# A change to a kernel

A Trainium2 kernel in raw Bass. Each change is traced through the code before it is run; then its result is given, and at the end why.

## The inputs

From the reference program:

~~~python
D_MODEL = 1024
BATCH = 1
SEQ = 512
DEPTH = 1
D_MIX = D_MODEL
HEAD_SIZE = 64
RWKV_DIM = D_MIX // 2
RWKV_HEADS = RWKV_DIM // HEAD_SIZE
POOL_DIM = D_MIX - RWKV_DIM
POOL_WINDOWS = (2, 4, 8, 16)
POOL_GROUPS = len(POOL_WINDOWS)
POOL_GROUP_DIM = POOL_DIM // POOL_GROUPS
DECAY_LORA = max(32, int(round(1.8 * D_MODEL ** 0.5 / 32)) * 32)
AAA_LORA = max(32, int(round(1.8 * D_MODEL ** 0.5 / 32)) * 32)
GATE_LORA = max(32, int(round(0.6 * D_MODEL ** 0.8 / 32)) * 32)
N_DIR = 2
RWKV_IN = 3 * RWKV_DIM + N_DIR * DECAY_LORA + N_DIR * AAA_LORA + GATE_LORA
D_IN = RWKV_IN + POOL_DIM
RWKV_SPLITS = (RWKV_DIM, 2 * RWKV_DIM, 3 * RWKV_DIM,
               3 * RWKV_DIM + N_DIR * DECAY_LORA,
               3 * RWKV_DIM + N_DIR * DECAY_LORA + N_DIR * AAA_LORA)
GN_EPS = 64e-5
RMS_EPS = 1e-5
N_KEYS = 128
N_EXPERTS = N_KEYS * N_KEYS
PEER_HEADS = 8
PEER_TOPK = 16
PEER_QDIM = 256
PEER_KHALF = PEER_QDIM // 2
PEER_BLOCK = 128
CHUNK = 64
N_PREV_CHUNKS = 8
def setup_inputs(seed=0):
    out = dict(first_inputs(seed))
    for name, value in second_inputs(seed + 1).items():
        if name != "x":
            out[name + "_2"] = value
    return out
def setup_inputs(seed=0):
    import zlib
    import numpy as np
    out = dict(_drawn_inputs(seed))
    spreads = {}
    factors = {'k_k': 3.299,
     'ln_x_w': 3.224,
     'ln_x_b': 3.119,
     'n1_g_2': 5.155,
     'n2_g_2': 5.327,
     'rel_bias_2': 4.732,
     'n3_g_2': 7.283,
     'nf_g_2': 2.781}
    for name, (base, spread) in spreads.items():
        noise = np.random.default_rng([zlib.crc32(name.encode()), seed]).standard_normal(out[name].shape)
        drawn = base * np.exp(spread * noise) if base else spread * noise
        out[name] = __import__('jax').numpy.asarray(drawn.astype(out[name].dtype))
    for name, factor in factors.items():
        out[name] = (out[name] * factor).astype(out[name].dtype)
    return out
~~~

## The kernel

This version passes the check below. Parts that the changes do not touch are left out, as marked.

~~~python
import numpy as np
from contextlib import ExitStack
import concourse.bass as bass
from concourse import mybir
F32 = mybir.dt.float32
F32R = mybir.dt.float32r
U32 = mybir.dt.uint32
ALU = mybir.AluOpType
ACT = mybir.ActivationFunctionType
AX = mybir.AxisListType
P = 128
T = 512
TT = T // P
D = 1024
KD = D // P
HEAD = 64
PAIRS = 4
CHUNK = 64
NCHUNK = T // CHUNK
SUB = 16
DECAY = float(np.exp(-0.5))
# ... lines 22 to 42 left out
V_AT, _at = {}, 0
for _name, _n in VECTORS:
    V_AT[_name] = (_at, _n)
    _at += _n
# ... lines 47 to 53 stand in the diff
    C_AT[_name] = (_at, _n)
    _at += _n
N_CONST = _at
class Signals:
# ... lines 58 to 74 left out
    def wait(self, back=0):
# ... lines 76 to 82 left out
def bcast(ap, axis, n):
    dims = [list(x) for x in ap.ap]
    dims.insert(axis, [0, n])
    return bass.AP(ap.tensor, ap.offset, dims)
# ... lines 87 to 93 left out
class Norm:
    def __init__(self, nc, ctx, tag, x, weight, ones, eps, normed=None, sq=None, arrive=(), width=T):
        def sb(name, *dims):
            return ctx.enter_context(nc.sbuf_tensor(f"{tag}_{name}", [P, *dims], F32))
# ... lines 98 to 113 left out
def gemm(nc, tag, w, kt, operands, nblocks, evacuation, norm=None, early=None, following=None, width=T, slots=SLOT):
    with ExitStack() as ctx:
        signal = Signals(nc, ctx)
        raw = ctx.enter_context(nc.sbuf_tensor(f"{tag}_w", [P, slots, kt, P], F32))
        w_hi = ctx.enter_context(nc.sbuf_tensor(f"{tag}_w_hi", [P, slots, kt, P], F32R))
        w_lo = ctx.enter_context(nc.sbuf_tensor(f"{tag}_w_lo", [P, slots, kt, P], F32R))
# ... lines 120 to 124 left out
        ev.out, ev.done, ev.free, ev.own, ev.half = out, signal(f"{tag}_products"), signal(f"{tag}_banks_free"), signal(
            f"{tag}_own"), signal(f"{tag}_half")
        done = ev.done
        size = 2 if kt <= 8 else 6
        ready = early.n if early else 0
# ... lines 130 to 189 left out
        def _(pe):
            def products(i, b, first_turn=False):
# ... lines 192 to 199 left out
                for k in range(kt):
# ... lines 201 to 209 left out
                    high, low = (early.hi[:, k], early.lo[:, k]) if at_hand else (w_hi[:, s, k], w_lo[:, s, k])
# ... lines 211 to 274 left out
        def _(dve):
            def low(n, count):
# ... lines 277 to 338 left out
    def scalar(self, nc, act, i, b):
        pass
# ... lines 341 to 343 left out
    def vector(self, nc, dve, i, b):
        nc.vector.tensor_tensor(self.dst(i * RING + b), self.out[:, b], self.factor, ALU.mult).then_inc(self.free, 1)
# ... lines 346 to 348 left out
    def vector(self, nc, dve, i, b):
        xb = at_block(self.x, i * RING + b)
        nc.vector.scalar_tensor_tensor(out=xb, in0=self.out[:, b], scalar=float(self.scale), in1=xb,
                                       op0=ALU.mult, op1=ALU.add).then_inc(self.free, 1)
class Swiglu(Evacuation):
    def __init__(self, hi, lo, silu, product, scale):
        self.hi, self.lo, self.silu, self.product, self.factor = hi, lo, silu, product, scale
    def scalar(self, nc, act, i, b):
        if b % 2 == 0:
            act.wait_ge(self.free, RING * i + (RING + b + 1))
            silu = self.silu[:, b // 2]
            nc.scalar.activation(silu, silu, ACT.Silu).then_inc(self.half, 1)
    def vector(self, nc, dve, i, b):
        n, j = i * (RING // 2) + b // 2, b // 2
        if b % 2 == 0:
            nc.vector.tensor_tensor(self.silu[:, j], self.out[:, b], self.factor, ALU.mult).then_inc(self.free, 1)
        else:
            product = self.product[:, j]
            dve.wait_ge(self.half, n + 1)
            nc.vector.tensor_tensor(product, self.out[:, b], self.silu[:, j], ALU.mult).then_inc(self.free, 1)
            dve.wait_ge(self.free, RING * i + (RING + b + 1))
            nc.vector.tensor_tensor(product, product, self.factor, ALU.mult).then_inc(self.own, 1)
            dve.wait_ge(self.own, n * 3 + 1)
            hi = at_block(self.hi, n)
            nc.vector.tensor_copy(hi, product).then_inc(self.own, 1)
            dve.wait_ge(self.own, n * 3 + 2)
            nc.vector.tensor_tensor(at_block(self.lo, n), product, hi.bitcast(F32), ALU.subtract).then_inc(self.own, 1)
            dve.wait_ge(self.own, n * 3 + 3)
# ... lines 377 to 379 left out
    def scalar(self, nc, act, i, b):
        if b % 2 == 0:
            n = i * (RING // 2) + b // 2
            for first in (C_GA, C_GB):
                g = at_block(self.pr, n + first)
                ins = nc.scalar.activation(g, g, ACT.Sigmoid)
            ins.then_inc(self.half, 1)
    def vector(self, nc, dve, i, b):
        if b % 2:
            n = i * (RING // 2) + b // 2
            dve.wait_ge(self.half, n + 1)
            ga, gb = at_block(self.pr, n + C_GA), at_block(self.pr, n + C_GB)
            nc.vector.tensor_tensor(ga, self.out[:, b - 1], ga, ALU.mult)
            nc.vector.tensor_tensor(gb, self.out[:, b], gb, ALU.mult).then_inc(self.free, 2)
            dve.wait_ge(self.free, RING * i + (RING + b + 1))
            nc.vector.tensor_tensor(at_block(self.m, n), ga, gb, ALU.add)
def ffn_out_and_norm(nc, w, a_hi, a_lo, x, scale, weight, consts, eps, store, early):
    with ExitStack() as ctx:
        signal = Signals(nc, ctx)
        def sb(name, *shape, dt=F32):
            return ctx.enter_context(nc.sbuf_tensor(name, [P, *shape], dt))
# ... lines 401 to 542 left out
def front(nc, io, x, x_in, const_sb, consts, vec, ar, bk, v, w_end, saved):
    gate_dram, bonus_dram, pool_dram = (s.rearrange("p (a t) -> p a t", a=PAIRS) for s in saved)
    w, weight = io["w_in"], vec("norm1")
    with ExitStack() as ctx:
        signal = Signals(nc, ctx)
        def sb(name, *shape, dt=F32):
            return ctx.enter_context(nc.sbuf_tensor(name, [P, *shape], dt))
        L = T + 2 * PAD
# ... lines 551 to 553 left out
        K, kk, R = sb("k_blocks", PAIRS, T), sb("kk", PAIRS, T), sb("r_blocks", PAIRS, T)
# ... lines 555 to 563 left out
        up, pool_w = v[:, 0:2].rearrange("p a t -> p (a t)").rearrange("p (a n) -> p a n", a=2), v[:, 3].rearrange("p (g n) -> p g n", g=4)
# ... lines 565 to 580 left out
        rested, half_shifted, shifted, own = map(signal, ("rested", "half_shifted", "shifted", "front_own"))
# ... lines 582 to 651 left out
        def _(pe):
# ... lines 653 to 682 left out
                nc.tensor.matmul(bank[rows], consts("heads")[:, 48:80], kk_sq[:, i % 2], start=True, stop=True
                                 ).then_inc(kk_summed, 1)
            def spread_kk():
# ... lines 686 to 690 left out
                for i in range(PAIRS):
                    rows = slice(32 * i, 32 * i + 32)
                    nc.tensor.matmul(za[:, i // 2, i % 2], sel[rows, :], inv[rows, :], start=True, stop=True).then_inc(kk_spread, 1)
            def lora_products(i):
# ... lines 695 to 704 left out
                for d in range(2):
                    rows = slice(HEAD * d, HEAD * d + HEAD)
# ... lines 707 to 858 left out
        def _(dve):
            a = nc.vector
            o = Own(dve, own)
            def low(n):
# ... lines 863 to 909 left out
            def behind(i):
                dve.wait_ge(keys_scaled, 2 * i + 2)
                a.tensor_tensor(K[:, i], bk[:, 0, 1, i], bk[:, 1, 1, i], ALU.add).then_inc(kds, 1)
                for d in range(2):
# ... lines 914 to 918 left out
                    a.tensor_tensor(bk[:, d, 1, i], bk[:, d, 1, i], cum[:, d], ALU.mult).then_inc(operands, 1)
# ... lines 920 to 945 left out
            def bonus(i):
                dve.wait_ge(bonus_sums, i + 1)
                dve.wait_ge(shifted, made(B_V + i))
                a.tensor_tensor(K[:, i], two_bank("bonus", i), v[:, i], ALU.mult).then_inc(bonuses, 1)
# ... lines 950 to 1013 left out
class OutFirst:
    def __init__(self, nc, ctx, w, pool_src):
        def sb(name, *shape, dt=F32):
            return ctx.enter_context(nc.sbuf_tensor(name, [P, *shape], dt))
# ... lines 1018 to 1023 left out
def recurrence(nc, ar, bk, v, w_end, consts, o, line, lines, first):
    with ExitStack() as ctx:
        signal = Signals(nc, ctx)
        def sb(name, *shape):
# ... lines 1028 to 1044 stand in the diff
        pool_in = [signal(f"pool_again_in{j}") for j in range(2)]
# ... lines 1046 to 1061 stand in the diff
            for i in TURNS:
                for name, ahead, chunks in steps:
                    if i + ahead in chunks:
                        n += 1
                        at[name, i + ahead] = n
            return at
        PE_AT, DVE_AT, ACT_AT = counts(PE_STEPS), counts(DVE_STEPS), counts(ACT_STEPS)
        block = ctx.enter_context(nc.Block())
        def inside(c):
            return 0 <= c < NCHUNK
        def token(c, d):
            return c if d == 0 else NCHUNK - 1 - c
        def at(c, d):
# ... lines 1075 to 1082 stand in the diff
        @block.sync
        def _(sp):
            W = line.shape[1]
            sp.dma_start(bass.AP(lines.tensor, 0, [[P * W, 8], [W, P], [1, W]]),
# ... lines 1087 to 1094 left out
        @block.gpsimd
        def _(gp):
            def place_v(c):
# ... lines 1098 to 1108 stand in the diff
                nc.gpsimd.tensor_copy(first.pool_hi[:, j], first.pool[:, j % 2]).then_inc(pool_rounded, 1)
                gp.wait_ge(pool_rounded, j + 1)
                nc.gpsimd.tensor_tensor(first.pool_lo[:, j], first.pool[:, j % 2], first.pool_hi[:, j].bitcast(F32), ALU.subtract
                                        ).then_inc(pool_parted, 1)
                gp.wait_ge(pool_parted, j + 1)
            def split_unit(u):
                gp.wait_ge(units_in[u], 16)
                nc.gpsimd.tensor_copy(first.w_hi[:, u], first.raw[:, u]).then_inc(w_rounded, 1)
                gp.wait_ge(w_rounded, u + 1)
                nc.gpsimd.tensor_tensor(first.w_lo[:, u], first.raw[:, u], first.w_hi[:, u].bitcast(F32), ALU.subtract).then_inc(w_parted, 1)
# ... lines 1119 to 1139 stand in the diff
                if (name, c) in DVE_AT:
                    pe.wait_ge(by_dve[d], DVE_AT[name, c])
            def scalar(name, c, d):
                if (name, c) in ACT_AT:
                    pe.wait_ge(by_act[d], ACT_AT[name, c])
            def product(out, lhs, rhs, start=True, stop=True):
                return nc.tensor.matmul(out, lhs, rhs, start=start, stop=stop)
            tiles = [(p, h, own, halves[1 - h]) for p in range(PAIRS) for h, own in enumerate(halves)]
            for i in TURNS:
                c, n = i + 1, i + 2
                A, D, Q, C = four(i)
# ... lines 1151 to 1257 stand in the diff
                        for p in range(PAIRS):
# ... lines 1259 to 1278 stand in the diff
            def ready(name, c, d):
# ... lines 1280 to 1286 stand in the diff
                        ready("DD", c, d)
                        copy(pair[:, d, :, 0:3:2], C[:, d]).then_inc(by_act[d], 1)
                    if c < TURNED:
                        for d in both:
# ... lines 1291 to 1306 stand in the diff
                        ready("KG", c, d)
                        copy(KG[:, d], Q[:, d, :, 0]).then_inc(by_act[d], 1)
                    for d in both:
                        ready("D8", c, d)
                        copy(pair[:, d, :, 0], C[:, d, :, 0]).then_inc(by_act[d], 1)
# ... lines 1312 to 1317 stand in the diff
                dve.wait_ge(pe_done[d], PE_AT[name, c])
            def made(name, c, d):
                dve.wait_ge(by_dve[d], DVE_AT[name, c])
            def mask(m):
                return bcast(consts(m), 1, PAIRS)
            t = nc.vector.tensor_tensor
# ... lines 1324 to 1339 stand in the diff
                        t(pair[:, d, :, 1], A[:, d, :, 0], RB[:, d, :, 0], ALU.add).then_inc(by_dve[d], 1)
                if inside(i):
# ... lines 1342 to 1347 stand in the diff
                if inside(c):
                    for d in both:
                        ready("R4", c, d)
                        made("R3", c, d)
# ... lines 1352 to 1373 stand in the diff
                        ends = bcast(w_end[:, d, token(i, d), :], 2, HEAD)
                        if i > 0:
                            t(S[c % 2][:, d], Q[:, d, :, 1], S[i % 2][:, d], ALU.add).then_inc(by_dve[d], 1)
                            made("St", i, d)
                            t(S[c % 2][:, d], S[c % 2][:, d], ends, ALU.mult).then_inc(by_dve[d], 1)
                        else:
                            t(S[1][:, d], Q[:, d, :, 1], ends, ALU.mult).then_inc(by_dve[d], 1)
                if inside(i):
                    for d in both:
                        ready("O", i, d)
                        if i > 0:
# ... lines 1385 to 1394 stand in the diff
        def sb(name, *shape, dt=F32):
            return ctx.enter_context(nc.sbuf_tensor(name, [P, *shape], dt))
        c, sq, inv, epst = sb("centred", PAIRS, T), sb("centred_sq", PAIRS, T), sb("head_inverse", T), sb("gn_eps", 1)
# ... lines 1398 to 1410 left out
        unit_of = {unit: u for u, unit in enumerate(OUT_UNITS)}
# ... lines 1412 to 1422 left out
        def _(gp):
            for p in range(PAIRS):
                if p == 0:
                    gp.wait_ge(loaded[0], 16)
                gp.wait_ge(shifted, p + 1)
                nc.gpsimd.tensor_tensor(bonus[:, p], bonus[:, p], gate[:, p], ALU.mult).then_inc(folded, 1)
        @block.tensor
        def _(pe):
            def mean(p):
# ... lines 1432 to 1434 left out
                nc.tensor.matmul(gn[:, p % 2], consts("heads"), o[:, 0, p], start=True, stop=True).then_inc(means, 1)
            def variance(p):
                pe.wait_ge(squares, p + 1)
                pe.wait_ge(centred, PAIRS - 1)
                rows = slice(32 * p, 32 * p + 32)
                nc.tensor.matmul(gn[rows, 0], consts("heads")[:, 48:80], sq[:, p], start=True, stop=True).then_inc(variances, 1)
            def spread_out(p):
# ... lines 1442 to 1445 left out
                rows = slice(32 * p, 32 * p + 32)
                nc.tensor.matmul(gn[:, (p + 1) % 2], sel[rows, :], inv[rows, :], start=True, stop=True).then_inc(spread, 1)
# ... lines 1448 to 1483 left out
        def _(act):
            def high(u):
# ... lines 1486 to 1488 left out
                nc.scalar.copy(w_hi[:, s], raw[:, s]).then_inc(rounded, 1)
# ... lines 1490 to 1492 left out
            def high_y(p):
                act.wait_ge(y_made, p + 1)
                nc.scalar.copy(hi[:, p], c[:, p]).then_inc(y_hi, 1)
# ... lines 1496 to 1515 left out
        def _(dve):
            a = nc.vector
            def low(u):
# ... lines 1519 to 1598 left out
    for at in range(SLOTS):
# ... lines 1600 to 1637 left out
def experts(nc, w, x, weight, keys, consts, uv_tab, norm_after, ffn_in, ffn_out, ffn_weight, next_w, kept):
    with ExitStack() as ctx:
        signal = Signals(nc, ctx)
        def sb(name, *shape, dt=F32):
            return ctx.enter_context(nc.sbuf_tensor(name, [P, *shape], dt))
# ... lines 1643 to 1701 left out
        scored0, copied0, scored, copied, routed, shifted, exped, own = map(signal, (
            "first_scores", "first_copied", "scores_ready", "scores_copied", "tile_routed", "gate_shifted",
            "gate_exped", "route_own"))
# ... lines 1705 to 1730 left out
        def unit_source(j):
            _, table, block, first, count = UNITS1[j]
            rows = (ffn_in, ffn_out)[table][block * P:(block + 1) * P, first * P:(first + count) * P]
# ... lines 1734 to 2474 left out
def mixer_in(nc, w, x, weight, consts, pr, rope_tables, lines, early, following):
    S_USE, T_USE = bank_table()
    s_users = list(S_USE)
    with ExitStack() as ctx:
        signal = Signals(nc, ctx)
        def sb(name, *shape, dt=F32):
            return ctx.enter_context(nc.sbuf_tensor(f"mix_{name}", [P, *shape], dt))
# ... lines 2482 to 2509 left out
        best, masked, toe_made = map(signal, ("index_best", "mask_made", "bias_made"))
# ... lines 2511 to 2545 left out
        def _(pe):
# ... lines 2547 to 2614 left out
            def weigh(u):
# ... lines 2616 to 2621 left out
                for j in range(t + 1):
                    for hh in range(2):
                        rows = slice(HEAD * hh, HEAD * hh + HEAD)
# ... lines 2625 to 2724 left out
        def _(dve):
            a = nc.vector
            def low(n):
# ... lines 2728 to 2859 left out
        signal = Signals(nc, ctx)
# ... lines 2861 to 2869 left out
def ahead_tensors(nc, ctx, tag, n):
    return [ctx.enter_context(nc.sbuf_tensor(f"{tag}_{name}", [P, n, P], dt)) for name, dt in (("w", F32), ("hi", F32R), ("lo", F32R))]
def swiglu_ffn(nc, tag, x, weight, consts, w_in, w_out, early=None, following=None, final=None):
    with ExitStack() as ctx:
        ahead = Ahead(*ahead_tensors(nc, ctx, f"{tag}_ahead", 6), w_out, 6)
        a = parts(nc, ctx, f"{tag}_a", KF)
        with ExitStack() as inner:
            norm = Norm(nc, inner, f"{tag}_norm", x, weight, consts("ones"), RMS_EPS2)
            silu = inner.enter_context(nc.sbuf_tensor(f"{tag}_silu", [P, 2, T], F32))
            product = inner.enter_context(nc.sbuf_tensor(f"{tag}_product", [P, 2, T], F32))
# ... lines 2880 to 2886 left out
def build(nc, io):
# ... lines 2888 to 2890 left out
    lines = nc.dram_tensor("bias_lines", [8 * P, line.shape[1]], F32).ap()
    saved = [nc.dram_tensor(f"{n}_kept", [P, PAIRS * T], F32).ap() for n in ("gate", "bonus", "pool")]
    x_in = io["x"].rearrange("p (k t) -> p k t", k=KD)
    with ExitStack() as whole:
        const_sb = whole.enter_context(nc.sbuf_tensor("const_sb", [P, N_CONST], F32))
        vec_sb = whole.enter_context(nc.sbuf_tensor("vec_sb", [P, N_VEC], F32))
        def consts(name):
            at, n = C_AT[name]
            return const_sb[:, at:at + n]
# ... lines 2900 to 2904 left out
        with ExitStack() as s1:
            ar = s1.enter_context(nc.sbuf_tensor("ar", [P, 2, 2, PAIRS, T], F32))
            with ExitStack() as early:
                bk = early.enter_context(nc.sbuf_tensor("bk", [P, 2, 2, PAIRS, T], F32))
# ... lines 2909 to 2925 left out
        with ExitStack() as s3:
            def sb(name, shape, dt=F32):
                return s3.enter_context(nc.sbuf_tensor(name, shape, dt))
# ... lines 2929 to 2941 left out
def _shape_constants():
    n = np.arange(P)
    head, tok = n // HEAD, n % HEAD
    same = head[:, None] == head[None, :]
    c = np.arange(HEAD)
    near = (tok[:, None] // SUB) == (c[None, :] // SUB)
    low, up = tok[:, None] > c[None, :], tok[:, None] < c[None, :]
    swap = np.zeros((P, P))
# ... lines 2950 to 2953 left out
        elif j < 16:
            swap[i - 8, i] = 1
    parts = {
# ... lines 2957 to 2965 stand in the diff
    }
    consts = np.concatenate([np.asarray(parts[k], np.float32) for k, _ in CONSTS], axis=1)
    t = np.arange(T)
    inv = [1.0 / (np.minimum(t + w // 2, T) - np.maximum(t - w // 2, 0)) for w in WINDOWS]
    edges = np.concatenate([np.concatenate([i[:PAD], i[T - PAD:]]) for i in inv])
    inv_counts = np.broadcast_to(edges.astype(np.float32)[None, :], (P, 4 * 2 * PAD))
    spread = np.zeros((P, P), np.float32)
# ... lines 2973 to 2975 left out
    freq = np.power(np.float32(500000.0), -np.arange(0, 16, 2, dtype=np.float32) / np.float32(16))
    ang = (t.astype(np.float32)[:, None] * freq[None, :]).astype(np.float32)
    cos, sin = np.cos(ang).T, np.sin(ang).T
    table = np.zeros((P, 2, T), np.float32)
    table[:, 0] = 1
    for h in range(2):
        for half, sign in ((0, -1), (1, 1)):
            rows = slice(HEAD * h + 8 * half, HEAD * h + 8 * half + 8)
            table[rows, 0] = cos
            table[rows, 1] = sign * sin
    return consts, np.ascontiguousarray(inv_counts), spread, table.reshape(P, 2 * T)
def _blocks(w):
    k, n = w.shape
    return np.ascontiguousarray(w.reshape(k // P, P, n // P, P).transpose(2, 1, 0, 3).reshape(n, k))
def _channels(a):
    return a.reshape(-1, P).T
def _widen(w, n):
    return np.concatenate([w, np.zeros((w.shape[0], n - w.shape[1]), w.dtype)], axis=1)
# ... lines 2994 to 2996 left out
    consts, inv_counts, spread, rope = _shape_constants()
# ... lines 2998 to 3045 left out
~~~

## The check

Each version is built for the chip and then run in the instruction-level simulator with its race detector on. The run must end, and the outputs must be finite and agree with the reference within bounds. A version can fail by a data race, a semaphore race, a deadlock, NaN or inf, wrong values, a read of memory that it has not written, or a refusal by the build. The simulator fills memory that was never written with NaN and refuses most reads of bytes that still belong to an earlier tile. The race detector takes semaphore waits and drains, with what follows from them, as order. Queue order serves between TensorE's matmuls and transposes, except in the row-tile case below; on another engine it does not order a compute instruction's write after an earlier compute instruction's read, whatever the distance. It also counts as data races, when nothing orders them, two engines on one PSUM bank and 32-partition quadrant, reads included; two matmuls from different row tiles of one tiling mode into one bank and quadrant; and two Pool instructions in which different Q7 cores both read or both write the same 16 partitions, the cores being counted from each operand's start partition. A wait on an engine's compute instruction covers its earlier compute instructions. Most reads of SBUF or PSUM bytes last written under another tensor's name are refused, padding included.

## Change 1, to the kernel above

~~~diff
--- before.py
+++ after.py
@@ -47,7 +47,7 @@
 N_VEC = _at
 CONSTS = [("ident", 128), ("ones", 128), ("heads", 128), ("swap", 128),
           ("low_near", 64), ("low_far", 64), ("up_near", 64), ("up_far", 64),
-          ("heads_up0", 128), ("heads_up1", 128), ("low_incl", 64), ("up_incl", 64), ("eye", 64),
+          ("past0", 128), ("past1", 128), ("eye", 64),
           ("reset", 512), ("slot", 16)]
 C_AT, _at = {}, 0
 for _name, _n in CONSTS:
@@ -1028,17 +1028,18 @@
             return ctx.enter_context(nc.sbuf_tensor(name, [P, 2, *shape, HEAD], F32))
         near, far, pair = sb("near", PAIRS), sb("far", PAIRS), sb("near_pair", PAIRS, 3)
         RB, RF = sb("RB", PAIRS, 2), sb("RF", PAIRS)
-        L, PP = sb("L", 2, PAIRS), [sb(f"PP{n}", 2, PAIRS) for n in range(3)]
+        LB, LP = sb("LB", PAIRS), [sb(f"LP{n}", 2, PAIRS, 2) for n in range(3)]
         X, X1, NT, KG = sb("X", PAIRS), sb("X1", PAIRS, 2), sb("NT", PAIRS), sb("KG", PAIRS)
         S = [sb(f"S{n}", PAIRS) for n in range(2)]
         TB = [sb(f"TB{n}", PAIRS, 2) for n in range(2)]
-        YV = [sb(f"YV{n}", PAIRS, 2) for n in range(2)]
+        YV = sb("YV", PAIRS, 2)
         banks = ctx.enter_context(nc.psum_tensor("rec_banks", [P, 2, 4, PAIRS, 2, HEAD], F32))
         pe_done = [signal(f"rec_products{d}") for d in range(2)]
         by_dve = [signal(f"rec_by_vector{d}") for d in range(2)]
         by_act = [signal(f"rec_by_scalar{d}") for d in range(2)]
         v_placed = [signal(f"rec_v_placed{d}") for d in range(2)]
         identity_added = [signal(f"rec_identity_added{d}") for d in range(2)]
+        masked = [signal(f"rec_masked{d}") for d in range(2)]
         spread = signal("bias_spread")
         pool_rounded, pool_parted, w_rounded, w_parted = map(signal, (
             "pool_again_rounded", "pool_again_parted", "first_units_rounded", "first_units_parted"))
@@ -1046,16 +1047,15 @@
         units_in = [signal(f"first_unit_in{u}") for u in range(OUT_RING)]
         LAST, TURNED = NCHUNK - 1, NCHUNK // 2
         EVERY, AFTER_FIRST, BUT_LAST = range(NCHUNK), range(1, NCHUNK), range(LAST)
-        PE_STEPS = (("DD", 1, EVERY), ("X", 0, AFTER_FIRST), ("V", 1, range(TURNED)), ("E", 1, EVERY), ("B", 1, EVERY), ("D4", 1, EVERY),
-                    ("K", 1, EVERY), ("X1", 0, EVERY), ("R3", 1, EVERY), ("KG", 1, EVERY), ("Y1", 0, EVERY), ("D8", 1, EVERY),
-                    ("Y2", 0, EVERY), ("R4", 1, EVERY), ("Lb", 2, EVERY), ("Y3", 0, EVERY), ("N", 1, EVERY), ("L", 2, EVERY),
-                    ("S", 0, BUT_LAST), ("O", 0, EVERY))
-        DVE_STEPS = (("X", 0, AFTER_FIRST), ("E", 1, EVERY), ("R3", 1, EVERY), ("Y1", 0, EVERY), ("Y2", 0, EVERY), ("R4", 1, EVERY),
-                     ("near", 2, EVERY), ("Y3", 0, EVERY), ("far", 2, EVERY), ("L", 2, EVERY), ("St", 0, range(1, LAST)), ("S", 0, BUT_LAST),
-                     ("O", 0, EVERY),
-                     ("PP", 2, EVERY))
-        ACT_STEPS = (("DD", 1, EVERY), ("V", 1, range(TURNED)), ("D4", 1, EVERY), ("TB", 1, EVERY), ("X1", 0, EVERY), ("KG", 1, EVERY),
-                     ("D8", 1, EVERY), ("N", 1, EVERY))
+        PE_STEPS = (("DD", 1, EVERY), ("V", 1, range(TURNED)), ("E", 1, EVERY), ("X", 0, AFTER_FIRST), ("K", 1, EVERY), ("B", 1, EVERY),
+                    ("D4", 1, EVERY), ("X1", 0, EVERY), ("D1", 0, AFTER_FIRST), ("R3", 1, EVERY), ("KG", 1, EVERY), ("Y1", 0, EVERY),
+                    ("D8", 1, EVERY), ("near", 2, EVERY), ("Y2", 0, EVERY), ("R4", 1, EVERY), ("LB", 2, EVERY), ("Y3", 0, EVERY),
+                    ("N", 1, EVERY), ("LP", 2, EVERY), ("S", 0, BUT_LAST), ("O", 0, EVERY))
+        DVE_STEPS = (("E", 1, EVERY), ("X", 0, AFTER_FIRST), ("R3", 1, EVERY), ("Y1", 0, EVERY), ("near", 2, EVERY), ("Y2", 0, EVERY),
+                     ("R4", 1, EVERY), ("LB", 2, EVERY), ("Y3", 0, EVERY), ("far", 2, EVERY), ("St", 0, range(1, LAST)), ("S", 0, BUT_LAST),
+                     ("O", 0, EVERY))
+        ACT_STEPS = (("DD", 1, EVERY), ("V", 1, range(TURNED)), ("RB", 1, EVERY), ("TB", 1, EVERY), ("D4", 1, EVERY), ("X1", 0, EVERY),
+                     ("KG", 1, EVERY), ("D8", 1, EVERY), ("N", 1, EVERY), ("LP", 2, EVERY))
         TURNS = range(-2, NCHUNK)
         def counts(steps):
             at, n = {}, 0
@@ -1075,8 +1075,8 @@
             return slice(token(c, d) * CHUNK, (token(c, d) + 1) * CHUNK)
         def four(i):
             return [banks[:, :, b] for b in (1, 3, 2 * (i % 2), 2 - 2 * (i % 2))]
-        def head_banks(i, d, plane):
-            return banks[:, d, 1 - i % 2:3 - i % 2, :, plane]
+        def head_bank(i, d, h):
+            return banks[:, d, 1 - i % 2 + h]
         both = (0, 1)
         halves = (slice(0, HEAD), slice(HEAD, P))
         eye = consts("eye")
@@ -1098,11 +1098,11 @@
                 for d in both:
                     turned_by, chunk = (d, c) if c < TURNED else (1 - d, LAST - c)
                     gp.wait_ge(by_act[turned_by], ACT_AT["V", chunk])
-                    if c >= 2:
-                        gp.wait_ge(pe_done[d], PE_AT["O", c - 2])
+                    if c >= 1:
+                        gp.wait_ge(pe_done[d], PE_AT["O", c - 1])
                     for h in both:
                         rows = halves[1 - h]
-                        nc.gpsimd.tensor_copy(YV[c % 2][rows, d, :, h], v[rows, :, at(c, d)]).then_inc(v_placed[d], 1)
+                        nc.gpsimd.tensor_copy(YV[rows, d, :, h], v[rows, :, at(c, d)]).then_inc(v_placed[d], 1)
                         gp.wait_ge(v_placed[d], 2 * c + h + 1)
             def split_pool(j):
                 gp.wait_ge(pool_in[j % 2], 16 * (j // 2 + 1))
@@ -1119,21 +1119,28 @@
                 gp.wait_ge(w_parted, u + 1)
             def add_identity(c):
                 for d in both:
-                    gp.wait_ge(by_dve[d], DVE_AT["L", c])
+                    gp.wait_ge(by_dve[d], DVE_AT["LB", c])
                     if c > 0:
                         gp.wait_ge(by_dve[d], DVE_AT["R4", c - 1])
-                    for h, own in enumerate(halves):
-                        nc.gpsimd.tensor_tensor(pair[own, d, :, 1], L[own, d, h], bcast(consts("eye")[own], 1, PAIRS), ALU.add
-                                                ).then_inc(identity_added[d], 1)
-            add_identity(0)
-            for c in EVERY:
-                if c < LAST:
-                    add_identity(c + 1)
-                place_v(c)
-                if c < PAIRS:
-                    split_pool(c)
-                else:
-                    split_unit(c - PAIRS)
+                    nc.gpsimd.tensor_tensor(pair[:, d, :, 1], LB[:, d], bcast(consts("eye"), 1, PAIRS), ALU.add
+                                            ).then_inc(identity_added[d], 1)
+            def mask_past(c):
+                for d in both:
+                    gp.wait_ge(by_act[d], ACT_AT["LP", c])
+                    past = LP[c % 3][:, d].rearrange("p h a b n -> p (h a) (b n)")
+                    nc.gpsimd.tensor_tensor(past, past, bcast(consts(f"past{d}"), 1, 2 * PAIRS), ALU.mult).then_inc(masked[d], 1)
+            for c in range(NCHUNK + 1):
+                if c < NCHUNK:
+                    add_identity(c)
+                    mask_past(c)
+                if c > 0:
+                    for d in both:
+                        gp.wait_ge(masked[d], min(c + 1, NCHUNK))
+                    place_v(c - 1)
+                    if c <= PAIRS:
+                        split_pool(c - 1)
+                    else:
+                        split_unit(c - 1 - PAIRS)
         @block.tensor
         def _(pe):
             def vector(name, c, d):
@@ -1151,107 +1158,135 @@
                 if inside(c):
                     for d in both:
                         vector("far", c, d)
-                        vector("L", c, d)
+                        vector("LB", c, d)
                         vector("St" if i > 1 else "S", i - 1, d)
                         for p, h, own, _ in tiles:
-                            product(C[own, d, p, 0], L[own, d, h, p], near[own, d, p])
+                            product(C[own, d, p, 0], LB[own, d, p], near[own, d, p])
+                    for d in both:
+                        if c < TURNED:
+                            scalar("LP", c, d)
+                        for p, h, own, other in tiles:
+                            mm = product(C[own, d, p, 1], near[own, d, p], LB[own, d, p])
+                            if c < TURNED:
+                                side = product(Q[other, d, p, 0], v[own, p, at(c, d)], eye[own])
+                        mm.then_inc(pe_done[d], 1)
+                        if c < TURNED:
+                            side.then_inc(pe_done[d], 1)
+                for d in both:
+                    if inside(c):
+                        pe.wait_ge(identity_added[d], c + 1)
+                        scalar("LP", c, d)
+                        scalar("DD", c, d)
+                        scalar("V", c, d)
+                    if inside(i) and i > 0:
+                        vector("S", i - 1, d)
+                        vector("O", i - 1, d)
+                    for p, h, own, other in tiles:
+                        if inside(c):
+                            mm = product(A[own, d, p], pair[own, d, p, 0], pair[own, d, p, 1:3])
+                        if inside(i) and i > 0:
+                            met = product(D[other, d, p, 0], ar[own, d, 0, p, at(i, d)], S[i % 2][own, d, p])
+                        if inside(c):
+                            side = product(Q[other, d, p, h], bk[own, d, 1, p, at(c, d)], eye[own])
+                    if inside(c):
+                        mm.then_inc(pe_done[d], 1)
+                    if inside(i) and i > 0:
+                        met.then_inc(pe_done[d], 1)
+                    if inside(c):
+                        side.then_inc(pe_done[d], 1)
+                if inside(c):
+                    for d in both:
+                        pe.wait_ge(pe_done[d], PE_AT["K", c])
                         for p, h, own, _ in tiles:
-                            mm = product(C[own, d, p, 1], near[own, d, p], L[own, d, h, p])
+                            mm = product(Q[own, d, p, h], bk[own, d, 0, p, at(c, d)], eye[own])
                         mm.then_inc(pe_done[d], 1)
+                for d in both:
+                    if inside(i):
+                        scalar("KG", i, d)
+                        vector("X", i, d)
+                    for p, h, own, other in tiles:
+                        if inside(c):
+                            mm = product(C[own, d, p, 0], pair[own, d, p, 2], pair[own, d, p, 0])
+                        if inside(i):
+                            side = product(D[other, d, p, 0], RF[own, d, p], (X if i else KG)[own, d, p])
+                    if inside(c):
+                        mm.then_inc(pe_done[d], 1)
+                    if inside(i):
+                        side.then_inc(pe_done[d], 1)
                 if inside(i) and i > 0:
                     for d in both:
-                        vector("S", i - 1, d)
-                        vector("O", i - 1, d)
+                        pe.wait_ge(pe_done[d], PE_AT["X1", i])
                         for p, h, own, _ in tiles:
-                            mm = product(D[own, d, p, 0], ar[own, d, 0, p, at(i, d)], S[i % 2][own, d, p])
-                        mm.then_inc(pe_done[d], 1)
-                if inside(c):
-                    if c < TURNED:
-                        for d in both:
-                            vector("PP", c, d)
-                            for p, h, own, other in tiles:
-                                mm = product(Q[other, d, p, 0], v[own, p, at(c, d)], eye[own])
-                            mm.then_inc(pe_done[d], 1)
-                    for d in both:
-                        pe.wait_ge(identity_added[d], 2 * c + 2)
-                        vector("PP", c, d)
-                        scalar("DD", c, d)
-                        scalar("V", c, d)
-                        for p, h, own, _ in tiles:
-                            mm = product(A[own, d, p], pair[own, d, p, 0], pair[own, d, p, 1:3])
-                            side = product(Q[own, d, p, h], bk[own, d, 0, p, at(c, d)], eye[own])
-                        mm.then_inc(pe_done[d], 1)
-                        side.then_inc(pe_done[d], 1)
-                    for d in both:
-                        pe.wait_ge(pe_done[d], PE_AT["B", c])
-                        for p, h, own, other in tiles:
-                            mm = product(C[own, d, p, 0], pair[own, d, p, 2], pair[own, d, p, 0])
-                            side = product(Q[other, d, p, h], bk[own, d, 1, p, at(c, d)], eye[own])
-                        mm.then_inc(pe_done[d], 1)
-                        side.then_inc(pe_done[d], 1)
-                if inside(i):
-                    if i > 0:
-                        for d in both:
-                            vector("X", i, d)
-                            for p, h, own, _ in tiles:
-                                product(D[own, d, p, 1], S[i % 2][own, d, p], ar[own, d, 1, p, at(i, d)])
-                    for d in both:
-                        scalar("KG", i, d)
-                        scalar("N", i, d)
-                        for p, h, own, _ in tiles:
-                            mm = product(D[own, d, p, 0], RF[own, d, p], (X if i else KG)[own, d, p])
+                            mm = product(D[own, d, p, 1], S[i % 2][own, d, p], ar[own, d, 1, p, at(i, d)])
                         mm.then_inc(pe_done[d], 1)
                 if inside(c):
                     for d in both:
                         vector("E", c, d)
+                        scalar("RB", c, d)
+                        scalar("D4", c, d)
+                        for p, h, own, _ in tiles:
+                            mm = product(A[own, d, p, 0], near[own, d, p], RB[own, d, p, 0])
+                        mm.then_inc(pe_done[d], 1)
+                    for d in both:
+                        pe.wait_ge(masked[d], c + 1)
                         scalar("TB", c, d)
                         for p, h, own, other in tiles:
-                            mm = product(A[own, d, p, 0], near[own, d, p], RB[own, d, p, 0])
-                            side = product(Q[own, d, p, 0], L[other, d, h, p], v[other, p, at(c, d)])
+                            mm = product(Q[other, d, p, 0], LP[c % 3][other, d, h, p, 0], v[other, p, at(c, d)])
                         mm.then_inc(pe_done[d], 1)
-                        side.then_inc(pe_done[d], 1)
                 if inside(i):
                     for d in both:
                         scalar("X1", i, d)
+                        scalar("N", i, d)
                         for p, h, own, _ in tiles:
                             mm = product(D[own, d, p, 0], NT[own, d, p], X1[own, d, p, 0])
                         mm.then_inc(pe_done[d], 1)
-                if inside(c):
-                    for d in both:
-                        for p, h, own, _ in tiles:
+                for d in both:
+                    if inside(n):
+                        scalar("KG", c, d)
+                    for p, h, own, other in tiles:
+                        if inside(c):
                             mm = product(C[own, d, p, 0], RB[own, d, p, 1], near[own, d, p])
+                        if inside(n):
+                            side = product(Q[other, d, p, 0], ar[own, d, 0, p, at(n, d)], bk[own, d, 0, p, at(n, d)])
+                    if inside(c):
                         mm.then_inc(pe_done[d], 1)
+                    if inside(n):
+                        side.then_inc(pe_done[d], 1)
                 if inside(i):
                     for d in both:
                         vector("Y1", i, d)
                         for p, h, own, _ in tiles:
                             mm = product(D[own, d, p, 0], NT[own, d, p], X[own, d, p])
                         mm.then_inc(pe_done[d], 1)
-                if inside(c):
-                    for d in both:
+                for d in both:
+                    if inside(c):
                         scalar("D8", c, d)
                         vector("R3", c, d)
-                        for p, h, own, _ in tiles:
+                    if inside(n):
+                        vector("near", n, d)
+                    for p, h, own, other in tiles:
+                        if inside(c):
                             mm = product(A[own, d, p, 0], pair[own, d, p, 0], pair[own, d, p, 1])
+                        if inside(n):
+                            side = product(Q[other, d, p, 1], bk[own, d, 0, p, at(n, d)], ar[own, d, 0, p, at(n, d)])
+                    if inside(c):
                         mm.then_inc(pe_done[d], 1)
-                if inside(n):
-                    for d in both:
-                        scalar("KG", c, d)
-                        for p, h, own, _ in tiles:
-                            mm = product(Q[own, d, p, 0], ar[own, d, 0, p, at(n, d)], bk[own, d, 0, p, at(n, d)])
+                    if inside(n):
+                        side.then_inc(pe_done[d], 1)
+                for d in both:
+                    if inside(i):
+                        vector("Y2", i, d)
+                    if inside(c):
+                        vector("R4", c, d)
+                    for p, h, own, other in tiles:
+                        if inside(i):
+                            mm = product(D[own, d, p, 0], NT[own, d, p], X[own, d, p])
+                        if inside(c):
+                            side = product(C[other, d, p, 1], far[own, d, p], RF[own, d, p])
+                    if inside(i):
                         mm.then_inc(pe_done[d], 1)
-                if inside(i):
-                    for d in both:
-                        vector("Y2", i, d)
-                        for p, h, own, _ in tiles:
-                            mm = product(D[own, d, p, 0], NT[own, d, p], X[own, d, p])
-                        mm.then_inc(pe_done[d], 1)
-                if inside(c):
-                    for d in both:
-                        vector("R4", c, d)
-                        for p, h, own, _ in tiles:
-                            mm = product(C[own, d, p, 1], far[own, d, p], RF[own, d, p])
-                        mm.then_inc(pe_done[d], 1)
+                    if inside(c):
+                        side.then_inc(pe_done[d], 1)
                 if inside(n):
                     for d in both:
                         scalar("N", c, d)
@@ -1259,20 +1294,19 @@
                             for b in both:
                                 for h, own in enumerate(halves):
                                     rows = own if b == 0 else halves[1 - h]
-                                    mm = product(banks[rows, d, 1 - i % 2 + h, p], bk[own, d, b, p, at(n, d)], ar[own, d, :, p, at(n, d)])
+                                    mm = product(head_bank(i, d, h)[rows, p], bk[own, d, b, p, at(n, d)], ar[own, d, :, p, at(n, d)])
                         mm.then_inc(pe_done[d], 1)
                 if inside(i):
                     for d in both:
                         vector("Y3", i, d)
                         vector("far", n, d)
-                        scalar("KG", c, d)
                         pe.wait_ge(v_placed[d], 2 * i + 2)
                         if i < LAST:
                             for p, h, own, _ in tiles:
-                                mm = product(Q[own, d, p, 1], TB[i % 2][:, d, p, h], YV[i % 2][:, d, p, h])
+                                mm = product(Q[own, d, p, 1], TB[i % 2][:, d, p, h], YV[:, d, p, h])
                             mm.then_inc(pe_done[d], 1)
                         for p, h, own, _ in tiles:
-                            mm = product(D[own, d, p, 0], YV[i % 2][:, d, p, h], PP[i % 3][:, d, h, p])
+                            mm = product(D[own, d, p, 0], YV[:, d, p, h], LP[i % 3][:, d, h, p, 1])
                         mm.then_inc(pe_done[d], 1)
         @block.scalar
         def _(act):
@@ -1280,7 +1314,7 @@
                 act.wait_ge(pe_done[d], PE_AT[name, c])
             copy = nc.scalar.copy
             for i in TURNS:
-                c = i + 1
+                c, n = i + 1, i + 2
                 A, D, Q, C = four(i)
                 if inside(c):
                     for d in both:
@@ -1291,16 +1325,20 @@
                             ready("V", c, d)
                             copy(v[:, :, at(c, d)], Q[:, d, :, 0]).then_inc(by_act[d], 1)
                     for d in both:
+                        act.wait_ge(by_dve[d], DVE_AT["E", c])
+                        copy(RB[:, d, :, 1], A[:, d, :, 1]).then_inc(by_act[d], 1)
+                    for d in both:
+                        ready("B", c, d)
+                        copy(TB[c % 2][:, d], Q[:, d]).then_inc(by_act[d], 1)
                         ready("D4", c, d)
                         copy(near[:, d], C[:, d, :, 0]).then_inc(by_act[d], 1)
-                        ready("K", c, d)
-                        copy(TB[c % 2][:, d], Q[:, d]).then_inc(by_act[d], 1)
                 if inside(i):
                     for d in both:
-                        ready("X1", i, d)
                         if i > 0:
+                            ready("D1", i, d)
                             copy(X1[:, d], D[:, d]).then_inc(by_act[d], 1)
                         else:
+                            ready("X1", i, d)
                             copy(X1[:, d, :, 0], D[:, d, :, 0]).then_inc(by_act[d], 1)
                 if inside(c):
                     for d in both:
@@ -1312,6 +1350,12 @@
                     for d in both:
                         ready("N", c, d)
                         copy(NT[:, d], C[:, d, :, 1]).then_inc(by_act[d], 1)
+                if inside(n):
+                    for d in both:
+                        ready("LP", n, d)
+                        for h in both:
+                            ins = copy(LP[n % 3][:, d, h], head_bank(i, d, h))
+                        ins.then_inc(by_act[d], 1)
         @block.vector
         def _(dve):
             def ready(name, c, d):
@@ -1324,16 +1368,15 @@
             for i in TURNS:
                 c, n = i + 1, i + 2
                 A, D, Q, C = four(i)
-                if inside(i) and i > 0:
-                    for d in both:
+                for d in both:
+                    if inside(c):
+                        ready("E", c, d)
+                        dve.wait_ge(identity_added[d], c + 1)
+                        t(RB[:, d, :, 0], A[:, d, :, 0], pair[:, d, :, 1], ALU.add).then_inc(by_dve[d], 1)
+                    if inside(i) and i > 0:
                         ready("X", i, d)
                         t(X[:, d], D[:, d, :, 0], KG[:, d], ALU.add).then_inc(by_dve[d], 1)
                 if inside(c):
-                    for d in both:
-                        ready("E", c, d)
-                        dve.wait_ge(identity_added[d], 2 * c + 2)
-                        t(RB[:, d, :, 0], A[:, d, :, 0], pair[:, d, :, 1], ALU.add)
-                        nc.vector.tensor_copy(RB[:, d, :, 1], A[:, d, :, 1]).then_inc(by_dve[d], 1)
                     for d in both:
                         ready("R3", c, d)
                         made("E", c, d)
@@ -1342,6 +1385,11 @@
                     for d in both:
                         ready("Y1", i, d)
                         t(X[:, d], D[:, d, :, 0], X1[:, d, :, 0], ALU.add).then_inc(by_dve[d], 1)
+                if inside(n):
+                    for d in both:
+                        ready("near", n, d)
+                        t(near[:, d], Q[:, d, :, 0], mask("low_near" if d == 0 else "up_near"), ALU.mult).then_inc(by_dve[d], 1)
+                if inside(i):
                     for d in both:
                         ready("Y2", i, d)
                         t(X[:, d], D[:, d, :, 0], X1[:, d, :, 0], ALU.add).then_inc(by_dve[d], 1)
@@ -1352,22 +1400,18 @@
                         t(RF[:, d], A[:, d, :, 0], pair[:, d, :, 1], ALU.add).then_inc(by_dve[d], 1)
                 if inside(n):
                     for d in both:
-                        ready("Lb", n, d)
-                        t(near[:, d], Q[:, d, :, 0], mask("low_near" if d == 0 else "up_near"), ALU.mult).then_inc(by_dve[d], 1)
+                        ready("LB", n, d)
+                        t(LB[:, d], Q[:, d, :, 1], mask("up_near" if d == 0 else "low_near"), ALU.mult).then_inc(by_dve[d], 1)
                 if inside(i):
                     for d in both:
                         ready("Y3", i, d)
-                        t(YV[i % 2][halves[0], d, :, 0], D[halves[0], d, :, 0], X1[halves[0], d, :, 0], ALU.add)
-                        t(YV[i % 2][halves[1], d, :, 1], D[halves[1], d, :, 0], X1[halves[1], d, :, 0], ALU.add).then_inc(by_dve[d], 1)
+                        t(YV[halves[0], d, :, 0], D[halves[0], d, :, 0], X1[halves[0], d, :, 0], ALU.add)
+                        t(YV[halves[1], d, :, 1], D[halves[1], d, :, 0], X1[halves[1], d, :, 0], ALU.add).then_inc(by_dve[d], 1)
                 if inside(n):
                     for d in both:
                         if inside(c):
                             ready("N", c, d)
                         t(far[:, d], Q[:, d, :, 0], mask("low_far" if d == 0 else "up_far"), ALU.mult).then_inc(by_dve[d], 1)
-                    for d in both:
-                        ready("L", n, d)
-                        heads = bcast(consts(f"heads_up{d}").rearrange("p (h n) -> p h n", h=2), 2, PAIRS)
-                        t(L[:, d], head_banks(i, d, 0), heads, ALU.mult).then_inc(by_dve[d], 1)
                 if inside(i) and i < LAST:
                     for d in both:
                         ready("S", i, d)
@@ -1385,10 +1429,6 @@
                             t(o[:, d, :, at(i, d)], D[:, d, :, 0], X1[:, d, :, 1], ALU.add).then_inc(by_dve[d], 1)
                         else:
                             nc.vector.tensor_copy(o[:, d, :, at(i, d)], D[:, d, :, 0]).then_inc(by_dve[d], 1)
-                if inside(n):
-                    for d in both:
-                        incl = bcast(mask("up_incl" if d == 0 else "low_incl"), 1, 2)
-                        t(PP[n % 3][:, d], head_banks(i, d, 1), incl, ALU.mult).then_inc(by_dve[d], 1)
 def mixer_out(nc, o, x, lnw, lnb, consts, saved_in, gate, bonus, sel, first):
     with ExitStack() as ctx:
         signal = Signals(nc, ctx)
@@ -2957,9 +2997,8 @@
         "ident": np.eye(P), "ones": np.ones((P, P)), "heads": same,
         "swap": swap,
         "low_near": low & near, "low_far": low & ~near, "up_near": up & near, "up_far": up & ~near,
-        "heads_up0": np.concatenate([np.where((head == h)[:, None], up & near, up) for h in range(2)], axis=1),
-        "heads_up1": np.concatenate([np.where((head == h)[:, None], low & near, low) for h in range(2)], axis=1),
-        "low_incl": tok[:, None] >= c[None, :], "up_incl": tok[:, None] <= c[None, :],
+        "past0": np.concatenate([up, tok[:, None] <= c[None, :]], axis=1),
+        "past1": np.concatenate([low, tok[:, None] >= c[None, :]], axis=1),
         "eye": tok[:, None] == c[None, :],
         "reset": np.broadcast_to((np.arange(T) % CHUNK != 0)[None, :], (P, T)),
         "slot": np.broadcast_to(np.arange(TOPK)[None, :], (P, TOPK)),
~~~

### Trace

1. The hunks in order.
 - Constants: `heads_up*` and `*_incl` go; `past0` and `past1` (128 columns each) arrive.
 - Tiles: `L` becomes `LB`, `PP` becomes three `LP`, and `YV` becomes one buffer. `masked` is new.
 - Step tables are reordered, with new names LB, LP, D1 and RB.
 - `head_bank` gives one bank per head.
 - Pool: `place_v` waits on O(c-1), `add_identity` takes one instruction, and `mask_past` is new.
 - PE: groups interleave two products, and several outputs move from `own` to `other`.
 - ACT: copies RB plane 1 and LP, and X1 waits D1.
 - DVE: E and X merge, near moves earlier, LB masks Q plane 1, and the L and PP masks go.

2. Do the counts match the issue order? PE increments per d run DD, V; E, X, K; B; D4, X1; D1; R3; KG; Y1; D8, near; Y2; R4, LB; Y3, N; LP; S; O. That is exactly `PE_STEPS`. DVE runs E, X, R3, Y1, near, Y2, R4, LB, Y3, far, St, S, O. ACT runs DD, V, RB, TB, D4, X1, KG, D8, N, LP. In interleaved groups the last `mm` precedes the last `side`. The Trainium skill's page "TensorE: Matmul & The Clock Gate" says matmuls complete in program order, so both increments hold.

3. Does moving halves break the values? near(n) and LB(n) now land on `other` (`Q[other, d, p, 0]`, `Q[other, d, p, 1]`), so for head 0 they, and then pair, RB and RF, sit on partitions 64-127. X comes from `D[other]` plus KG; KG is `Q[other]` from LP and v on the other rows, so head 0's X is also on 64-127. X1 computes `D[other]` from `RF[own]` and `X[own]`, which returns head 0 to 0-63. N does the same through `C[other, d, p, 1]`. D1 writes `D[own, d, p, 1]`, so NT, X1, Y and YV agree on 0-63. The layout is consistent.

4. Are the masks equivalent? LB is bk by ar under up&near for d=0, as the own rows of `heads_up0` were. LP plane 0 is used only on the other rows, where the old mask was plain up. Plane 1 of `past0` is `<=`, the old up_incl. The view `(h a) (b n)` is 8 by 128, against a broadcast of 128 columns 8 times. All LP rows are written: b=0 fills own, b=1 fills other.

5. Row tiles in one bank and quadrant. Banks are A=1 and D=3. At i=0, Q=0 and C=2; at i=1, Q=2 and C=0. `head_bank` gives banks 1 and 2 at even i, 0 and 1 at odd i, hence always A and C. These changes of row tile are checked:
 - K (row own to other), then B (row own to own): `pe.wait_ge(pe_done[d], PE_AT["K", c])`.
 - B, then KG (row other to other): `scalar("TB", c, d)`.
 - KG, then near: `scalar("KG", c, d)`.
 - X1, then D1: an explicit wait on X1. At i=0 D1 is absent, and Y1 waits `scalar("X1", i, d)`.
 - D8 (own), then N (other): `scalar("D8", c, d)` before R4.
 - R4 and N, then LP: `scalar("N", c, d)`, whose ACT copy waited on PE N.
 - LP, then V, K or E at the next turn: `scalar("LP", c, d)`.
 None of these pairs is left open.

6. Two engines on one bank. A is read by DVE E, then by ACT RB, which waits `DVE_AT["E", c]`; PE R3 waits both. Q plane 0 is masked by DVE near, and PE LB waits `vector("near", n, d)`. Far reads Q again while PE works in C, A and D; PE S waits far. ACT LP reads A and C while PE S and O write Q and D. The next write to A waits LP; the next write to the old Q, now C, waits far, LB and St. At i=-1, St and S of -2 have no table entry and nothing was written by S.

7. The removed `scalar("KG", c, d)` before S matters most at i=6, where n=8 and no far wait exists. Could S(6) write Q while ACT copies KG(7)? PE already took `scalar("D8", 7, d)` before R4, and D8 follows KG in ACT's counts. The gap is covered.

8. SBUF reuse. near(n) overwrites what D8(c) reads, but DVE waits PE near, whose increment follows D8. LB(n) overwrites what Pool and DD(c) read; DVE E waited `identity_added` c+1, and that wait covers Pool, while PE LB covers DD. X1(i) at ACT overwrites what DVE O(i-1) read; D1(i) follows PE's `vector("O", i - 1, d)`. KG(c) overwrites what DVE X(i) read; PE waited vector X before X1. LP[3%3] at i=1 overwrites LP(0), last read by O(0), which PE issued before LP(3) and whose DVE reader it awaited. LP(7) takes the slot of LP(4) likewise.

9. Single YV. Pool writes the other rows for c after PE O(c-1), which also covers S(c-1). DVE writes the own rows at Y3(i), having waited on PE O(i-1) in its own earlier turn. `v_placed` 2i+2 still counts two copies per chunk: 2, 10 and 16 for i = 0, 4, 7. All four row/head pieces of YV have a writer.

10. Pool cores. `mask_past` and `add_identity` start at partition 0, so their core shares agree. `place_v` may start at 64, where the core mapping shifts. Before it comes `gp.wait_ge(masked[d], min(c + 1, NCHUNK))` for both d, which also covers the identities; at c=8 the value is 8. Each copy then waits its own `v_placed`, so the next full-height instruction is ordered.

11. Can Pool stop the ring? Iteration 0 needs LB(0) and LP(0), both from turn -2. Iteration 4 needs R4(3), LB(4) and LP(4) of turn 2, then V(3) and O(2), also turn 2; turn 3 needs identity(4), masked 5, and v_placed for chunk 3. O(2) does not wait on identity(4). Iteration 8 only places chunk 7 after O(6). No cycle. ACT's RB needs E, which needs only the identity and PE E; X1 needs D1, which needs PE X1. Every wait points backwards.

12. First reads and waits on inputs. PE KG reads LP after masked c+1; O(i) inherits it. At c=4 v was turned by the other direction at chunk 3, whose V copy PE already awaited. KG(7) before DVE X(7) is inherited from D8(7) through PE X. Y1 takes NT after `scalar("N", i, d)`.

13. Legality and space. Pool touches only SBUF. LP copies are 64 by 8 floats per bank, one bank each. Every start is 0 or 64. Growth is 24576-12288 for LP, less 4096 for YV, 2048 for L and 512 for constants: 5632 bytes per partition. The full total depends on the omitted allocations of `OutFirst` and others, so it cannot be formed. Uses of the deleted masks in omitted lines are likewise not visible.

14. The riskiest new access is the write into a bank last written by the other row tile, above all D1 after X1; it is closed by `pe.wait_ge(pe_done[d], PE_AT["X1", i])`. Next is S over KG at turn 6, closed by the D8 wait. No printed line leaves a fault, and the remaining doubt is space. The forecast is that the version passes.

Verdict before the run: it passes the check (chance of passing: 84 in 100).

### Result

The version passed the check. It also gave the right result on a Trainium2 chip.

## Why change 1 passed

A near version failed with a data race:

~~~text
PsumBankConflict: PSUM bank conflict (core 0): DVE READ(rec_banks) and the earlier Activation READ(rec_banks) both use PSUM bank 1, partitions 0-31, and nothing orders them: the earlier instruction is Activation instruction #144 and engine DVE is only synchronized with Activation instructions through #142.
Prior Instruction I-5167 : ACT TensorCopy wait:S[rec_products0]>=6 out=[dt.float32@RB_set+64:[[1024, 128], [128, 4], [1, 64]]] in=[dt.float32@rec_banks_set+576:[[4096, 128], [128, 4], [1, 64]]]  update:S[rec_by_scalar0]++1
[cut]
~~~

From that version to this one:

~~~diff
--- before.py
+++ after.py
@@ -1135,4 +1135,6 @@
                     mask_past(c)
                 if c > 0:
+                    for d in both:
+                        gp.wait_ge(masked[d], min(c + 1, NCHUNK))
                     place_v(c - 1)
                     if c <= PAIRS:
@@ -1214,4 +1216,5 @@
                 if inside(i) and i > 0:
                     for d in both:
+                        pe.wait_ge(pe_done[d], PE_AT["X1", i])
                         for p, h, own, _ in tiles:
                             mm = product(D[own, d, p, 1], S[i % 2][own, d, p], ar[own, d, 1, p, at(i, d)])
@@ -1323,5 +1326,5 @@
                             copy(v[:, :, at(c, d)], Q[:, d, :, 0]).then_inc(by_act[d], 1)
                     for d in both:
-                        ready("E", c, d)
+                        act.wait_ge(by_dve[d], DVE_AT["E", c])
                         copy(RB[:, d, :, 1], A[:, d, :, 1]).then_inc(by_act[d], 1)
                     for d in both:
~~~

It holds because DVE and ACT take turns on bank A. For chunk c, DVE step E reads plane 0, `A[:, d, :, 0]`, and ACT step RB reads plane 1, `A[:, d, :, 1]`. For each d both lie in one bank (bank 1 for d=0) across all partitions. ACT now starts only after `act.wait_ge(by_dve[d], DVE_AT["E", c])`. PE's R3 group then waits `vector("E", c, d)` and `scalar("RB", c, d)` before it writes A again, so DVE's R3 read is ordered too.

The near version had `ready("E", c, d)` there. Both engines then waited on PE's E and neither waited on the other (DVE's further wait is on Pool's `identity_added`). The other two waits that the repair adds concern Pool and bank D, not this message. The message fits: its ACT read at `rec_banks_set+576` is bank 1 (512) plus plane 1 (64). Its wait `rec_products0>=6` is E of chunk 0, after near, LB, LP, DD and V (1 to 5). The DVE read is not named by step; it is likely E of chunk 0.

The deciding rule is in the message: two reads of one bank and partition quadrant by different engines need an order. The Trainium skill's PSUM page agrees and reports ScalarE and VectorE reads colliding on trn2, even at disjoint columns. In the kernel before the change both reads were on DVE, so no second engine was involved. The near version on a chip: not run.

The trace in hindsight. The forecast was right. Step 6 decided it: it put DVE E before ACT RB through `DVE_AT["E", c]` and had R3 wait for both; the first of these orders is what the near version lacked. Step 14 ranked a different access as riskiest.

Step 5 lists B, then KG as a change of row tile, but it is none: both groups write each half of the partitions from the rows of that same half. Its conclusion stands.

Step 11 is false in "Iteration 8 only places chunk 7": at c=8 the `else` branch also runs `split_unit(3)`. This adds no cycle to the recurrence, since it waits on `units_in` and Pool's own counters.

Step 13's growth recounts to 5632 bytes. Its doubts, the space total and other uses of the deleted masks, rested on left-out lines; the passing build and run settle both.

To carry over. When part of a PSUM evacuation moves from VectorE to ScalarE, check that the two reads of the same bank and quadrant are ordered against each other, not only against the matmul, even where they read different columns.
